# A change to a kernel

A Trainium2 kernel in raw Bass. Each change is traced through the code before it is run; then its result is given, and at the end why.

## The inputs

From the reference program:

~~~python
D_MODEL = 1024
BATCH = 1
SEQ = 256
DEPTH = 2
GRID_W = 64
CTX_LEN = 256
EPS = 1e-6
ROPE_BASE = 10000.0
QBLOCK = 128
N_MOD = 6
MLA_HEADS = 4
MLA_Q_RANK = 256
MLA_KV_RANK = 128
MLA_NOPE = 64
MLA_ROPE = 32
MLA_V = 64
MLA_SCALE = (MLA_NOPE + MLA_ROPE) ** -0.5
SWA_HEADS = 4
SWA_KV_HEADS = 2
SWA_HEAD_DIM = 64
SWA_WINDOW = 128
SWA_SCALE = SWA_HEAD_DIM ** -0.5
DIFF_HEADS = 4
DIFF_QK = 32
DIFF_V = 64
DIFF_SCALE = DIFF_QK ** -0.5
POOL_WINDOWS = (2, 4, 8, 16)
POOL_GROUP = 64
MIX_A = MLA_HEADS * MLA_V
MIX_B = SWA_HEADS * SWA_HEAD_DIM
MIX_C = DIFF_HEADS * DIFF_V
MIX_D = len(POOL_WINDOWS) * POOL_GROUP
D_MIX = MIX_A + MIX_B + MIX_C + MIX_D
IN_SIZES = (MLA_Q_RANK, MLA_KV_RANK, MLA_ROPE,
            SWA_HEADS * SWA_HEAD_DIM, SWA_KV_HEADS * SWA_HEAD_DIM, SWA_KV_HEADS * SWA_HEAD_DIM,
            2 * DIFF_HEADS * DIFF_QK, 2 * DIFF_HEADS * DIFF_QK, DIFF_HEADS * DIFF_V,
            MIX_D)
D_IN = sum(IN_SIZES)
N_EXPERT_GROUPS = 4
D_EXPERT = 512
def setup_inputs(seed: int = 0) -> dict:
    key = jax.random.key(seed)
    ks = jax.random.split(key, 24)
    f32 = jnp.float32
    def nrm(k, shape, scale):
        return jax.random.normal(k, shape, f32) * scale
    return {
        "x": nrm(ks[0], (BATCH, SEQ, D_MODEL), 1.0),
        "c": nrm(ks[1], (BATCH, D_MODEL), 1.0),
        "ctx": nrm(ks[2], (BATCH, CTX_LEN, D_MODEL), 1.0),
        "c_ctx": nrm(ks[3], (D_MODEL,), 1.0),
        "ada_w": nrm(ks[4], (DEPTH, D_MODEL, N_MOD * D_MODEL), 0.5 * D_MODEL ** -0.5),
        "ada_b": nrm(ks[5], (DEPTH, N_MOD * D_MODEL), 0.02),
        "norm_g": 1.0 + nrm(ks[6], (DEPTH, 4, D_MODEL), 0.05),
        "w_in": nrm(ks[7], (DEPTH, D_MODEL, D_IN), D_MODEL ** -0.5),
        "mla_q_gain": 1.0 + nrm(ks[8], (DEPTH, MLA_Q_RANK), 0.05),
        "mla_kv_gain": 1.0 + nrm(ks[9], (DEPTH, MLA_KV_RANK), 0.05),
        "mla_w_uq": nrm(ks[10], (DEPTH, MLA_Q_RANK, MLA_HEADS * (MLA_NOPE + MLA_ROPE)), MLA_Q_RANK ** -0.5),
        "mla_w_ukv": nrm(ks[11], (DEPTH, MLA_KV_RANK, MLA_HEADS * (MLA_NOPE + MLA_V)), MLA_KV_RANK ** -0.5),
        "swa_sink": nrm(ks[12], (DEPTH, SWA_HEADS), 0.5),
        "diff_lambda": nrm(ks[13], (DEPTH, 4, DIFF_QK), 0.1),
        "diff_subln": 1.0 + nrm(ks[14], (DEPTH, DIFF_V), 0.05),
        "pool_w": nrm(ks[15], (DEPTH, len(POOL_WINDOWS), POOL_GROUP, POOL_GROUP), POOL_GROUP ** -0.5),
        "pool_scale": 1.0 + nrm(ks[16], (DEPTH, MIX_D), 0.1),
        "w_out": nrm(ks[17], (DEPTH, D_MIX, D_MODEL), D_MIX ** -0.5),
        "router_gw": nrm(ks[18], (DEPTH, D_MODEL, N_EXPERT_GROUPS), D_MODEL ** -0.5),
        "router_gb": nrm(ks[19], (DEPTH, N_EXPERT_GROUPS), 0.01),
        "router_ew": nrm(ks[20], (DEPTH, D_MODEL, N_EXPERTS), D_MODEL ** -0.5),
        "router_eb": nrm(ks[21], (DEPTH, N_EXPERTS), 0.01),
        "exp_w_gu": nrm(ks[22], (DEPTH, N_EXPERTS, D_MODEL, 2 * D_EXPERT), D_MODEL ** -0.5),
        "exp_w_down": nrm(ks[23], (DEPTH, N_EXPERTS, D_EXPERT, D_MODEL), D_EXPERT ** -0.5),
    }
def setup_inputs(seed=0):
    import zlib
    import numpy as np
    out = dict(_drawn_inputs(seed))
    spreads = {}
    factors = {'mla_kv_gain': 8.0,
     'swa_sink': 64.0,
     'router_gb': 3.499,
     'diff_subln': 5.161,
     'router_eb': 5.585}
    for name, (base, spread) in spreads.items():
        noise = np.random.default_rng([zlib.crc32(name.encode()), seed]).standard_normal(out[name].shape)
        drawn = base * np.exp(spread * noise) if base else spread * noise
        out[name] = jnp.asarray(drawn.astype(out[name].dtype))
    for name, factor in factors.items():
        out[name] = (out[name] * factor).astype(out[name].dtype)
    return out
~~~

## The kernel

This version passes the check below. Parts that the changes do not touch are left out, as marked.

~~~python
import concourse.bass as bass
from concourse import mybir
from contextlib import ExitStack
import numpy as np
F32 = mybir.dt.float32
BF16 = mybir.dt.bfloat16
I32 = mybir.dt.int32
ALU = mybir.AluOpType
ACT = mybir.ActivationFunctionType
AX = mybir.AxisListType
ds = bass.ds
P = 128
D = 1024
KD = D // P
SEQ = 256
NTOK = 512
DEPTH = 2
GRID_W = 64
EPS = 1e-6
HEADS = 4
MLA_NOPE, MLA_ROPE, MLA_V = 64, 32, 64
MLA_QK = MLA_NOPE + MLA_ROPE
MLA_SCALE = MLA_QK ** -0.5
SWA_D, SWA_WINDOW = 64, 128
SWA_SCALE = SWA_D ** -0.5
DIFF_QK = 32
DIFF_SCALE = DIFF_QK ** -0.5
N_EXP, N_GRP, PER_GRP, F_EXP = 16, 4, 4, 512
BLK = 32
MORE = NTOK // BLK - 1
QUADS = P // BLK
MAXBLK = (2 * NTOK + N_EXP * (BLK - 1)) // BLK
COLS = MAXBLK + 3
LAM_INIT = [0.8 - 0.6 * float(np.exp(-0.3 * L)) for L in range(DEPTH)]
NEG = -1e30
LN_EXP = "natural_log_exp_and_others"
C_CQ, C_CKV, C_KR, C_BQ, C_BK, C_BV, C_DQ, C_DK, C_DV, C_U, C_END = (
    0, 256, 384, 416, 672, 800, 928, 1184, 1440, 1696, 1952)
IN_CHUNKS = [(C_CQ, C_BQ), (C_BQ, C_DQ), (C_DQ, C_DV), (C_DV, C_END)]
CST = {}
def constants():
    cols, parts = 0, []
    def put(name, a):
        nonlocal cols
        full = np.zeros((P, a.shape[1]), np.float32)
        full[:a.shape[0]] = a
        CST[name] = (cols, cols + a.shape[1])
        cols += a.shape[1]
        parts.append(full)
# ... lines 50 to 56 left out
    def rope(dim, start, stop):
        rows = SEQ // GRID_W
        row = np.repeat(np.arange(rows), GRID_W).astype(np.float32)
        col = np.tile(np.arange(GRID_W), rows).astype(np.float32)
        n = dim // 4
        inv = (10000.0 ** (-np.arange(n, dtype=np.float32) / n)).astype(np.float32)
        ang = np.concatenate([row[:, None] * inv, col[:, None] * inv], -1)
        c, s = np.ones((P, SEQ), np.float32), np.zeros((P, SEQ), np.float32)
        for b in range(start, stop, dim):
            for i in range(dim):
                c[b + i] = np.cos(ang[:, i % (dim // 2)])
                s[b + i] = np.sin(ang[:, i % (dim // 2)])
        return c, s
# ... lines 70 to 76 stand in the diff
        put("sin_" + name, s)
    t = np.arange(SEQ)
    inv_count = np.zeros((P, 2, SEQ), np.float32)
    for g, w in enumerate((2, 4, 8, 16)):
        cnt = np.minimum(t - w // 2 + w, SEQ) - np.maximum(t - w // 2, 0)
        inv_count[64 * (g % 2):64 * (g % 2) + 64, g // 2] = 1.0 / cnt
    put("inv_count", inv_count.reshape(P, -1))
    put("before", np.triu(np.ones((P, P)), 1) - 1.0)
    q, k = np.arange(P)[:, None], np.arange(SEQ)[None]
    put("band", np.concatenate([np.where(np.abs(k - q - P * i) <= SWA_WINDOW, 0.0, NEG) for i in range(2)], 1))
    put("earlier", np.tile((np.arange(4)[None, :] < np.arange(4)[:, None]).reshape(1, 16), (P, 1)))
    for layer, tiles in ((0, 4), (1, 2)):
        put(f"within{layer}", np.tile(np.arange(16 * tiles) % tiles > 0, (P, 1)))
    put("count", np.tile(np.arange(64), (P, 1)))
    put("quad", np.arange(P)[:, None] // BLK)
# ... lines 92 to 97 stand in the diff
CONSTANTS = constants()
class Marks:
    def __init__(self, nc, ctx, known):
        self.nc, self.ctx, self.known = nc, ctx, known
# ... lines 102 to 106 left out
    def mark(self, family, *keys, by=1):
        self.count[family] = self.count.get(family, 0) + by
        for key in keys:
            assert key not in self.where, key
            self.where[key] = (family, self.count[family])
        return self.sem(family), by
    def name(self, family, key):
        self.where[key] = (family, self.count[family])
    def at(self, *key):
        if self.known is None:
            return self.sem("unknown"), 1
        family, n = self.known.where[key]
        return self.sem(family), n
    def bank(self, *job):
        return (self.known or self).bank_of.get(job, 0)
def hybrid_block(nc, A, out, known=None):
    ctx = ExitStack()
    with ctx:
        M = Marks(nc, ctx, known)
        mark, at, sem = M.mark, M.at, M.sem
        def sb(name, shape, dt=F32):
            return ctx.enter_context(nc.sbuf_tensor(name, shape, dt))
        def scratch(name, shape, dt=F32):
# ... lines 130 to 139 left out
        R1 = sb("R1", [P, 4 * D])
# ... lines 141 to 143 left out
        def part(region, lo, n, s=None, **kw):
            a = region[:, lo:lo + n]
            return a.rearrange(s, **kw) if s else a
# ... lines 147 to 158 left out
        places = {name: [] for name, *_ in attention_places(NTOK)}
        for n in (NTOK, SEQ):
            o = 0
            for name, width, s, kw in attention_places(n):
                if (name, n) == ("dqz", NTOK):
                    places[name].append(part(W[1], 8 * D, width, s, **kw))
                    continue
                places[name].append(part(W[0], o, width, s, **kw))
                o += width
            assert o <= EXP_W
# ... lines 169 to 174 stand in the diff
        h_scaled = [part(R1, i * D, D) for i in range(2)]
        amp2_row, gate1_row = part(R1, 2 * D, D), part(R1, 3 * D, D)
        gate3_row = [part(W[0], s * D, D) for s in range(2)]
        ya = [part(R1 if i < 2 else spare_w, i % 2 * 2 * D, D) for i in range(4)]
        yb = [part(R1 if i < 2 else spare_w, (i % 2 * 2 + 1) * D, D) for i in range(4)]
        lat = sb("lat", [P, 4 * NTOK])
        cq = part(lat, 0, 2 * NTOK, "p (j t) -> p j t", j=2)
        ckv = part(lat, 2 * NTOK, NTOK)
        kr = part(lat, 3 * NTOK, NTOK)
        y_sb = [part(lat, i * 256, 256) for i in range(2)]
# ... lines 185 to 204 left out
        w_uq = sb("w_uq", [P, 2, 384])
# ... lines 206 to 255 left out
        RING, B_SUM, B_ADA = range(6), 6, 7
        def C(name, rows_=P):
            a, b = CST[name]
            return cst[0:rows_, a:b]
        ident = C("ident")
        inv_count = C("inv_count").rearrange("p (j t) -> p j t", j=2)
# ... lines 262 to 265 left out
        def streams_of(n):
            return [(lo, lo + SEQ) for lo in range(0, n, SEQ)]
        def tiles(L):
# ... lines 269 to 275 stand in the diff
        def turned(L, u):
            return probT[u % (2 if units(L)[u][0] == "diff" else 4)]
        def turned_before(L, u):
# ... lines 279 to 282 left out
        def units(L):
            return [(kind, qt, h) for kind in KINDS for qt in range(q_tokens(L) // P) for h in range(HEADS)]
# ... lines 285 to 288 left out
        def rows_at(L):
            return 2 * (len(units(L)) // 3) - 2
        TILES = {"cq0": (0, 0), "cq1": (P, 0), "ckv": (C_CKV, 1), "kr": (C_KR, 1), "bk": (C_BK - C_BQ, 1), "bq0": (0, 0),
# ... lines 292 to 305 stand in the diff
        n_stage0 = len(items)
        stage1 = [(("in", 1, 0), 3), (("in", 1, 1), 4), (("in", 1, 2), 5), (("ada", 1, 4), 1), (("ada", 1, 5), 2),
                  (("ada", 1, 6), 0), (("ada", 1, 7), 2), (("in", 1, 3), 3), (("ada", 1, 8), 0), (("ada", 1, 9), 4),
                  (("ada", 1, 10), 0), (("ada", 1, 11), 4), (("out", 1, 0), 3), (("out", 1, 1), 5)]
        items += [it for it, _ in stage1]
# ... lines 311 to 341 left out
        def _(pe):
# ... lines 343 to 349 left out
            def take(*job, banks=RING):
                bank = min(banks, key=lambda x: taken.get(x, -1))
                reuse(bank, ("read",) + job)
                M.bank_of[job] = bank
                return psum[:, bank, :]
# ... lines 355 to 360 left out
            def ada_item(S, it):
                _, L, i = it
# ... lines 363 to 386 left out
            def project(L):
                S, nq = f"pe_in{L}", q_tokens(L)
                def tile(name, w, t, lo, hi):
                    col, _ = TILES[name]
# ... lines 391 to 407 left out
                for c, names in enumerate((("cq0", "cq1", "ckv", "kr"), ("bk", "bv", "bq0", "bq1"),
# ... lines 409 to 412 left out
                    if c == 0 and L:
                        for name in ("cq0", "cq1"):
                            tile(name, w, take(name, L), 0, SEQ).then_inc(*mark(S, ("filled", name, L)))
                        turn_combined("pe_comb1", L, 1)
                        t = {name: take(name, L) for name in ("ckv", "kr")}
                        for lo in (0, SEQ):
                            for name in ("ckv", "kr"):
                                mm = tile(name, w, t[name], lo, lo + SEQ)
                                if lo:
                                    used = [("used", item_no[it])] if name == "kr" else []
                                    mm.then_inc(*mark(S, ("filled", name, L), *used))
                        continue
                    for name in names:
                        t = take(name, L)
                        if name in VALUES:
                            width, tts = VALUES[name]
                            col = (C_BV - C_BQ) if name == "bv" else 0
# ... lines 430 to 436 left out
                        mm.then_inc(*mark(S, ("filled", name, L), *used))
# ... lines 438 to 450 left out
            def rotate(S, L, name, x, kind, lo, hi):
                pe.wait_ge(*at("tile", L, name))
                t = take("rot", L, name)
                r = C("rot_" + kind)
                nc.tensor.matmul(t[lo:hi, 0:SEQ], r[lo:hi, lo:hi], x, start=True, stop=True)\
                    .then_inc(*mark(S, ("filled", "rot", L, name)))
            def latent_projections(L):
                S, nq = f"pe_lat{L}", q_tokens(L)
                pe.wait_ge(*at("const"))
                for name in ("kr", "bk", "bq0", "bq1"):
                    x, kind, lo, hi = ROPES[L][name]
                    rotate(S, L, name, x, kind, lo, hi)
                if L:
# ... lines 464 to 475 stand in the diff
                    nc.tensor.matmul(t[0:MLA_NOPE, :], w_ukv[:, h * P:h * P + MLA_NOPE], ckv, start=True, stop=True)\
                        .then_inc(*mark(S, ("filled", "ka", L, h)))
                wv = w_ukv[:, :].rearrange("p (h c) -> p h c", h=HEADS)[:, :, MLA_NOPE:P]
                for j in range(2):
                    t = take("va", L, j)
                    for i in range(2):
                        tt = 2 * j + i
# ... lines 483 to 491 stand in the diff
                ring = range(B_ADA if L == 0 else 8)
                def scores(u):
                    kind, qt, h = U[u]
                    nk = NTOK if qt < 2 else SEQ
# ... lines 496 to 502 stand in the diff
                        nc.tensor.matmul(t[:, 0:nk], qas[L][0:MLA_QK, h, qs], kas[L][0:MLA_QK, h, keys], start=True, stop=True)\
                            .then_inc(*mark(S, ("filled", "s", L, u, 0)))
                    elif kind == "swa":
                        if qt == 0 and h == 0:
                            pe.wait_ge(*at("q_zero", L))
                            pe.wait_ge(*at("roped", L, "bq1"))
                        t = take("s", L, u, 0, banks=ring)
                        local = qt < 2
                        if local:
                            nc.tensor.matmul(t[:, 0:SEQ], bqz[L][:, h, qs], bks[L][:, 0:SEQ], start=True, stop=False)
# ... lines 513 to 515 left out
                        mm.then_inc(*mark(S, ("filled", "s", L, u, 0)))
                    else:
                        if qt == 0 and h == 0:
                            pe.wait_ge(*at("dq_split", L, 1))
                            pe.wait_ge(*at("roped", L, "dk1"))
                        j = h // 2
                        for v in range(2):
                            t = take("s", L, u, v, banks=ring)
                            nc.tensor.matmul(t[:, 0:nk], dqs[L][:, j, 2 * (h % 2) + v, qs], dks[L][:, j, keys],
                                             start=True, stop=True).then_inc(*mark(S, ("filled", "s", L, u, v)))
                def turn(u):
# ... lines 527 to 531 left out
                    mm.then_inc(*mark(S, ("filled", "pT", L, u)))
                def pair_values(u):
# ... lines 534 to 546 left out
                    mm.then_inc(*mark(S, ("filled", "o", L, u - 1), ("filled", "o", L, u)))
                def values(u):
# ... lines 549 to 557 left out
                    t = take("o", L, u, banks=spare(ring))
                    for i in range(n):
                        mm = nc.tensor.matmul(t[:, 0:64], turned(L, u)[:, i, :], dvs[L][:, k0 + i, h * 64:h * 64 + 64], start=(i == 0), stop=(i == n - 1))
                    mm.then_inc(*mark(S, ("filled", "o", L, u)))
                per = len(U) // 3
                for i in range(len(U) + AHEAD + 1):
                    if i < len(U):
                        scores(i)
                    if AHEAD <= i < len(U) + AHEAD:
# ... lines 567 to 575 stand in the diff
                        nc.tensor.transpose(t[0:64, 0:P], row_src[:, :], ident).then_inc(*mark(S, ("filled", "rowT", L)))
                        pe.wait_ge(*at("rt_ab", L))
                        t = take("rt_c", L, banks=ring)
                        for k in range(KD):
                            mm = nc.tensor.matmul(t[:, 0:40], ones[:, :], w_rtb[:, k, :, :], start=(k == 0), stop=(k == KD - 1))
                        mm.then_inc(*mark(S, ("filled", "rt_c", L)))
                    if i in merged_at(L):
                        merge_diff(L, merged_at(L)[i], ring)
                    if i == 2 * per + AHEAD + 4:
                        for j in range(2):
                            pe.wait_ge(*at("dg", L, j))
                            t = take("pool", L, j, banks=ring)
                            nc.tensor.matmul(t[:, 0:nq], w_pool[:, j, :], dgs[L][:, j, 0:nq], start=True, stop=True)\
                                .then_inc(*mark(S, ("filled", "pool", L, j)))
# ... lines 590 to 600 left out
            def merge_diff(L, q, banks=range(8)):
                pe.wait_ge(*at("om", L, "diff", q))
# ... lines 603 to 605 left out
                mm.then_inc(*mark(f"pe_mix{L}", ("filled", "mT", L, "diff", q)))
# ... lines 607 to 665 left out
                nc.tensor.matmul(t[:, 0:n], C("before"), chosen[:, 0:n], start=True, stop=False)
# ... lines 667 to 689 left out
                            pe.wait_ge(sem(f"w_{('lo', 'hi')[k // 4]}{place}"), landed)
# ... lines 691 to 731 left out
            def turn_combined(S, L, s):
                for tt in (2 * s, 2 * s + 1):
                    pe.wait_ge(*at("xs", L, tt))
                for kk in range(KD // 2):
# ... lines 736 to 741 left out
                    mm.then_inc(*mark(S, ("filled", "yT", L, s, kk)))
# ... lines 743 to 746 left out
            for k in range(KD):
# ... lines 748 to 750 left out
                mm.then_inc(*mark(S0, ("filled", "x0", k)))
# ... lines 752 to 756 left out
            nc.tensor.transpose(t[:, P:P + 96], bias_rows[0:96, :], ident[0:96, 0:96])\
                .then_inc(*mark(S0 + "_vec", ("filled", "vec")))
# ... lines 759 to 762 left out
            for L in range(DEPTH):
# ... lines 764 to 767 left out
                latent_projections(L)
                mix(L)
                project_out(L)
# ... lines 771 to 777 stand in the diff
            eng.wait_ge(*at("pads"))
            for g in range(4):
                lo = 64 * (g % 2)
                eng.dma_start(w_pool[lo:lo + 64, g // 2, lo:lo + 64], A["pool_w"][L, g])\
                    .then_inc(*mark(S, *([("small_w", L)] if g == 3 else []), by=16))
        def read(eng, *job):
            eng.wait_ge(*at("filled", *job))
            return psum[:, M.bank(*job), :]
        @block.scalar
        def _(act):
# ... lines 788 to 794 left out
            def finish_rstd(S, tag, last, span, width, free, bank=B_SUM):
# ... lines 796 to 802 left out
                a(rstd[:, lo:hi], rstd[:, lo:hi], ACT.Exp, scale=-0.5).then_inc(*mark(S, ("rstd", tag)))
            def norm_stats(L, tt, junk):
# ... lines 805 to 807 left out
                a(rs[:, 28, tt:tt + 1], rs[:, 26, tt:tt + 1], ACT.Ln, scale=1.0 / D, bias=C("eps")).then_inc(*mark(S, ("x_ln", L, tt)))
                act.wait_ge(*at("x_ln", L, tt))
                a(rs[:, 29, tt:tt + 1], rs[:, 28, tt:tt + 1], ACT.Exp, scale=-0.5).then_inc(*mark(S, ("x_rstd", L, tt)))
            def half_stats(S, key, col, tt, src, between=None):
# ... lines 812 to 816 left out
                a(c[1], c[0], ACT.Identity, scale=1.0 / D, bias=C("eps")).then_inc(*mark(S, (key, "part")))
                a(rstd[:, :], src(1), ACT.Square, accum_out=c[2]).then_inc(*mark(S, (key, "sq", 1)))
                act.wait_ge(*at(key, "sq", 1))
                a(c[3], c[2], ACT.Ln, scale=1.0 / D, bias=c[1]).then_inc(*mark(S, (key, "ln")))
                act.wait_ge(*at(key, "ln"))
                a(c[4], c[3], ACT.Exp, scale=-0.5).then_inc(*mark(S, (key, "rstd")))
            def modulate_combined(L, s):
                S = f"act_mod{L}{s}"
                act.wait_ge(*at("amp", L, 0))
                for kk in range(KD // 2):
                    src = read(act, "yT", L, s, kk)
                    for i in range(2):
                        k = 2 * kk + i
                        a(hT[:, k, s * SEQ:(s + 1) * SEQ], src[:, i * SEQ:(i + 1) * SEQ], ACT.Identity,
                          scale=amp[L][:, 0, k, s:s + 1], bias=mod[L][:, k, s:s + 1])\
                            .then_inc(*mark(S, ("h", L, s, k), *([("read", "yT", L, s, kk)] if i else [])))
            def copy(S, dst, job, n=NTOK, lo=0, hi=P, scale=1.0, keys=()):
                src = read(act, *job)[lo:hi, 0:n]
                a(dst, src, ACT.Copy, scale=scale).then_inc(*mark(S, ("read", *job), *keys))
            def project(L):
                S, nq = f"act_in{L}", q_tokens(L)
# ... lines 838 to 841 left out
                for j in range(2):
                    act.wait_ge(*at("read", f"cq{j}", L))
# ... lines 844 to 846 left out
                for g in range(4):
                    keys = [("read", "kr", L), ("tile", L, "kr")] if g == 3 else []
                    a(kr[64:96, g * P:(g + 1) * P], src[MLA_ROPE * g:MLA_ROPE * (g + 1), 0:P], ACT.Copy).then_inc(*mark(S, *keys))
                if L:
                    act.wait_ge(*at("used", item_no[("ada", 1, 4)]))
                copy(S, bks[L], ("bk", L), keys=[("tile", L, "bk")])
                finish_rstd(S, ("cq", L), 1, (0, nq), 256, ("ckvn", L - 1) if L else None)
                square(S, ("ckv", L), 0, ckv, NTOK, 0)
                copy(S, bvs[L][:, :, :].rearrange("p t c -> p (t c)"), ("bv", L), keys=[("v", L, "swa")])
                for j in range(2):
                    src = read(act, f"bq{j}", L)
                    for b in range(2 if nq > SEQ else 0):
                        a(bqz[L][64 * b:64 * b + 64, 2 * b + j, SEQ:nq], src[64 * b:64 * b + 64, SEQ:nq], ACT.Copy, scale=SWA_SCALE)
                    a(bqs[L][:, j, :], src[:, 0:SEQ], ACT.Copy, scale=SWA_SCALE)\
                        .then_inc(*mark(S, ("read", f"bq{j}", L), ("tile", L, f"bq{j}")))
# ... lines 862 to 869 stand in the diff
                         keys=[("v", L, "diff")] if j else [])
                for j in range(2):
                    if L == 0:
# ... lines 873 to 876 left out
                    ns = nq // SEQ
                    a(up[j][:, 0:ns, 16:16 + SEQ], src[:, 0:nq].rearrange("p (s t) -> p s t", s=ns), ACT.Copy)\
                        .then_inc(*mark(S, ("read", f"u{j}", L)))
            def latent_projections(L):
# ... lines 881 to 893 stand in the diff
                per = len(U) // 3
                def softmax(u):
                    kind, qt, h = U[u]
                    nk = NTOK if qt < 2 else SEQ
                    act.wait_ge(*at("nmax", L, u))
                    if u > AHEAD:
                        act.wait_ge(*at("filled", "pT", L, u - AHEAD - 1))
                    if u >= 8:
                        act.wait_ge(*at(*(("read", "o") if U[u - 8][0] == "diff" else ("prob",)), L, u - 8))
# ... lines 903 to 912 left out
                def probs_out(u):
# ... lines 914 to 916 left out
                    if turned_before(L, u) >= 0:
                        act.wait_ge(*at("filled", "o", L, turned_before(L, u)))
# ... lines 919 to 1046 left out
            def rest_of_loads():
                with nc.allow_non_contiguous_dma(reason="small vectors"):
                    _, lo = CST["soon"]
# ... lines 1050 to 1088 left out
        def _(v):
            tt_, ts, stt = nc.vector.tensor_tensor, nc.vector.tensor_scalar, nc.vector.scalar_tensor_tensor
            red = nc.vector.tensor_reduce
            def ada_rows(S, L, r):
# ... lines 1093 to 1096 left out
                if (L, r) != (0, 0):
                    v.wait_ge(*at("filled", "adaT", *((L, r - 1) if r else (L - 1, 2))))
                nc.vector.tensor_copy(ada_sb[:, :], psum[:, B_ADA, :]).then_inc(*mark(S, ("ada_sb", L, r)))
            def ada_fold(S, L, r):
                for k in range(KD):
# ... lines 1102 to 1106 left out
                    if k == 0:
                        ts(ada_acc, w, c, None, ALU.mult).then_inc(*mark(S, ("fold", L, r, k)))
# ... lines 1109 to 1112 left out
            def ada_columns(S, L, r):
                t = read(v, "adaT", L, r).rearrange("p (q g c) -> p q g c", q=4, g=4)
                for q in range(4):
                    dst = mod[L][:, r * 16:(r + 1) * 16, :].rearrange("p (g q) s -> p q g s", q=4)[:, q, :, :]
                    b = ada_bT[:, L * 48 + r * 16:L * 48 + (r + 1) * 16].rearrange("p (g q) -> p q g", q=4)[:, q, :]
                    ins = tt_(dst, t[:, q, :, 0:2], b.unsqueeze(2).to_broadcast([P, 4, 2]), ALU.add)
                ins.then_inc(*mark(S, ("read", "adaT", L, r)))
# ... lines 1120 to 1125 left out
                    tt_(amp[L][:, 1, :, :], mod[L][:, 16:24, :], gains(1), ALU.mult).then_inc(*mark(S, ("amp", L, 1)))
                else:
                    tt_(amp[L][:, 3, :, :], mod[L][:, 40:48, :], gains(3), ALU.mult)
                    stt(amp[L][:, 2, :, :], mod[L][:, 32:40, :], 1.0, gains(2), ALU.add, ALU.mult).then_inc(*mark(S, ("amp", L, 2)))
# ... lines 1130 to 1136 stand in the diff
                v.wait_ge(*at("read", "rot", L, name))
                v.wait_ge(*at("x_cos", L, name))
                if name[:2] == "bq":
                    for b in range(2):
                        r = slice(64 * b, 64 * b + 64)
                        ins = tt_(bqz[L][r, 2 * b + int(name[2]), 0:SEQ], rope_c[i][r, :], rope_s[i][r, :], ALU.add)
                    ins.then_inc(*mark(S, ("roped", L, name)))
                else:
                    tt_(x, rope_c[i][lo:hi, :], rope_s[i][lo:hi, :], ALU.add).then_inc(*mark(S, ("roped", L, name)))
            def latents(L):
                S, nq = f"v_lat{L}", q_tokens(L)
                v.wait_ge(*at("rstd", ("cq", L)))
                for j in range(2):
                    stt(cq[:, j, 0:nq], cq[:, j, 0:nq], vecT[:, 64 + 2 * L + j:65 + 2 * L + j], rstd[:, 0:nq], ALU.mult, ALU.mult)\
# ... lines 1151 to 1153 left out
                if L:
                    ada_rows(S, 1, 1)
                    ada_fold(S, 1, 2)
# ... lines 1157 to 1166 stand in the diff
            def rope_late(S, L, name):
                rope(S, L, name)
                if name[:2] == "dq":
# ... lines 1170 to 1176 stand in the diff
                    ins.then_inc(*mark(S, ("dq_split", L, j)))
            def mix(L):
                S = f"v_mix{L}"
                U, nq = units(L), q_tokens(L)
                per = len(U) // 3
                def maxima(u):
# ... lines 1183 to 1185 left out
                    if u >= 8:
                        v.wait_ge(*at("read", "s", L, u - 8, 1 if U[u - 8][0] == "diff" else 0))
                        if U[u - 8][0] == "swa":
                            v.wait_ge(*at("sink", L, u - 8))
                    for j in range(2 if kind == "diff" else 1):
                        ins = red(s_[:, j:j + 1], read(v, "s", L, u, j)[:, 0:nk], AX.X, ALU.max, negate=True)
                    if kind == "swa":
                        ins.then_inc(*mark(S, ("smax", L, u)))
                        v.wait_ge(*at("smax", L, u))
                        ins = tt_(s_[:, 0:1], s_[:, 0:1], neg_sink[:, L * 4 + h:L * 4 + h + 1], ALU.min)
                    ins.then_inc(*mark(S, ("nmax", L, u)))
                def weigh(u):
# ... lines 1198 to 1200 left out
                    v.wait_ge(*at("read", "s", L, u, 1 if kind == "diff" else 0))
# ... lines 1202 to 1213 left out
                    if kind != "diff":
                        v.wait_ge(*at("rinv", L, u))
                        p = prob[u % (AHEAD + 1)][:, 0:nk]
                        ts(p, p, s_[:, 7:8], None, ALU.mult).then_inc(*mark(S, ("prob", L, u)))
# ... lines 1218 to 1225 left out
                for i in range(len(U) + AHEAD + 2):
# ... lines 1227 to 1236 left out
                        outputs(i - AHEAD - 2)
                    for q in range(tiles(L)):
                        if i == diff_out(L, q):
# ... lines 1240 to 1247 stand in the diff
                    if L == 0 and i - 1 in ADA_TURN:
                        ada_columns(S, *ADA_TURN[i - 1])
                diff_norm(L, tiles(L) - 1)
            def diff_sums(L, q):
                S = f"v_mix{L}"
                if q == 0:
                    v.wait_ge(*at("filled", "o", L, 2 * (len(units(L)) // 3) - 1))
# ... lines 1255 to 1258 left out
                red(dstat[:, q, 0:4], tmp.rearrange("p (h c) -> p h c", h=HEADS), AX.X, ALU.add).then_inc(*mark(S, ("dsum", L, q)))
            def diff_norm(L, q):
# ... lines 1261 to 1263 left out
                tt_(o_, o_, dstat[:, q, 8:12].unsqueeze(2).to_broadcast([P, HEADS, 64]), ALU.mult).then_inc(*mark(S, ("on", L, q)))
                v.wait_ge(*at("on", L, q))
                tt_(o_, o_, subln[:, L, :].unsqueeze(1).to_broadcast([P, HEADS, 64]), ALU.mult).then_inc(*mark(S, ("om", L, "diff", q)))
            def add_out(L):
# ... lines 1268 to 1282 left out
                    nc.vector.tensor_copy(hT[:, 4:8, tt * P:(tt + 1) * P], src).then_inc(*mark(S, ("read", "xt", L, tt, 1), ("xT", L, tt, 1)))
                def scale(tt):
# ... lines 1285 to 1289 left out
                def logits(tt):
                    v.wait_ge(*at("read", "rt_c", L))
                    v.wait_ge(*at(("x2", L, tt), "rstd"))
                    dst = lg[:, 0:20 * n].rearrange("p (g t j) -> p g t j", g=5, t=n)[:, :, tt, :]
# ... lines 1294 to 1305 left out
            def route(L):
# ... lines 1307 to 1357 left out
                for off, src in ((T_NB, nb32[:, 1:17]), (T_START, start32[:, 0:16]), (T_CUM, start32[:, 1:17]), (T_TOTAL, start32[:, 16:17])):
                    ins = ts(tabs[L][:, off:off + src.shape[1]], src, 1.0 / BLK, None, ALU.mult)
# ... lines 1360 to 1410 left out
            def combine(L):
# ... lines 1412 to 1418 left out
                def add_to_x(tt):
# ... lines 1420 to 1423 left out
                    dst = x_tok[:, tt, :] if L == 0 else ya[tt]
# ... lines 1425 to 1437 left out
            def shared_rows():
# ... lines 1439 to 1444 left out
                for L in range(DEPTH):
                    ins = tt_(dlp[:, L, :, :], d[:, L, :, 0, :], d[:, L, :, 1, :], ALU.mult)
# ... lines 1447 to 1450 left out
                for L in range(DEPTH):
                    ins = stt(neg_lam[:, L:L + 1], dlp[:, L, 1, 0:1], -LAM_INIT[L], dlp[:, L, 0, 0:1], ALU.add, ALU.subtract)
# ... lines 1453 to 1456 left out
            ts(c_t[:, :, :], c_t[:, :, :], 1.0, None, ALU.add).then_inc(*mark(S0, ("c1",)))
# ... lines 1458 to 1471 left out
            nc.vector.tensor_copy(ada_bT[:, :], t[:, P:P + 96]).then_inc(*mark(S0, ("read", "vec")))
# ... lines 1473 to 1479 left out
            v.wait_ge(*at("const"))
            nc.vector.tensor_copy(band[:, :], C("band"))
            nc.vector.tensor_copy(ident16[:, :], ident).then_inc(*mark("v_band", ("band",)))
            for L in range(DEPTH):
                if L:
                    v.wait_ge(*at("filled", "yT", 1, 0, KD // 2 - 1))
# ... lines 1486 to 1495 left out
        def _(g_):
            gt = nc.gpsimd.tensor_tensor
            def zero_queries(L):
                g_.wait_ge(*at("filled", "ckv", L))
                if L:
                    g_.wait_ge(*at("used", item_no[("ada", 1, 4)]))
                nc.gpsimd.memset(bqz[L][64:P, 0:2, :], 0.0)
# ... lines 1503 to 1509 stand in the diff
                    if n:
                        g_.wait_ge(*at("x_cos", L, order[n - 1]))
                    if n >= 2:
                        g_.wait_ge(*at("roped", L, order[n - 2]))
                    gt(rope_c[n % 2][lo:hi, :], x, C("cos_" + kind)[lo:hi, :], ALU.mult).then_inc(*mark(S, ("x_cos", L, name)))
            def pooling(L, j):
                S, ns = f"g_pool{L}", q_tokens(L) // SEQ
                n = [0]
                def step(ins, *keys):
                    n[0] += 1
                    ins.then_inc(*mark(S, ("pstep", L, j, n[0]), *keys))
# ... lines 1521 to 1524 left out
                if j == 0:
                    g_.wait_ge(*at("x_cos", L, "dk1"))
# ... lines 1527 to 1538 left out
            def vectors(L):
                S = f"g_vec{L}"
                g_.wait_ge(*at("amp", L, 2))
                if L:
                    g_.wait_ge(*at("filled", "rowT", L - 1))
# ... lines 1544 to 1548 left out
                if L:
                    g_.wait_ge(*at("filled", "lg", L - 1, tiles(L - 1) - 1))
                for s in range(2):
                    gt(w_rta[:, s, :, :], w_rt[:, :, :], amp[L][:, 2, :, s].unsqueeze(2).to_broadcast([P, KD, 20]), ALU.mult)
                    ins = gt(w_rtb[:, :, s, :], w_rt[:, :, :], mod[L][:, 24:32, s].unsqueeze(2).to_broadcast([P, KD, 20]), ALU.mult)
                ins.then_inc(*mark(S, ("rt_ab", L)))
# ... lines 1555 to 1560 left out
            def route(L):
# ... lines 1562 to 1568 left out
                for tt in range(nt):
# ... lines 1570 to 1576 left out
                    dst = h_out.rearrange("p (a k r) -> p k a r", a=QUADS, k=KD)
# ... lines 1578 to 1640 left out
        def _(sp):
            def load(n):
# ... lines 1643 to 1647 left out
                dst = staged(it) if it[0] != "ada" else stage[buf].rearrange("p (k c) -> p k c", k=2)
                sp.dma_start(dst, stage_source(it)).then_inc(*mark(f"dma_stage{buf}", ("staged", n), by=16))
            DONE = {"lo": "lo_done", "hi": "gu_done", "dn": "y_done"}
            def load_piece(L, e, place, piece):
# ... lines 1652 to 1655 left out
                dst = pieces[place][piece].rearrange("p (k n) -> p k n", k=4)
# ... lines 1657 to 1688 left out
                sp.wait_ge(*at("filled", "lg", L, tiles(L) - 1))
# ... lines 1690 to 1712 left out
def kernel(**inputs):
# ... lines 1714 to 1725 left out
    _, counts = build(None)
    nc, _ = build(counts)
    r = _run(nc, [arrays], core_ids=[0])
    return r.results[0]["out_0_dram"]
~~~

## The check

Each version is built for the chip and then run in the instruction-level simulator with its race detector on. The run must end, and the outputs must be finite and agree with the reference within bounds. A version can fail by a data race, a semaphore race, a deadlock, NaN or inf, wrong values, a read of memory that it has not written, or a refusal by the build. The simulator fills memory that was never written with NaN and refuses most reads of bytes that still belong to an earlier tile.

## Change 1, to the kernel above

~~~diff
--- before.py
+++ after.py
@@ -70,7 +70,7 @@
     put("ident", np.eye(P))
     put("eps", np.full((P, 1), EPS))
     CST["soon"] = (0, cols)
-    for name, dim, a, b in (("mla", MLA_ROPE, MLA_NOPE, MLA_QK), ("swa", SWA_D, 0, P), ("diff", DIFF_QK, 0, P)):
+    for name, dim, a, b in (("swa", SWA_D, 0, P), ("diff", DIFF_QK, 0, P)):
         put("rot_" + name, rot(dim, a, b))
         c, s = rope(dim, a, b)
         put("cos_" + name, c)
@@ -92,6 +92,7 @@
     for layer, tiles in ((0, 4), (1, 2)):
         put(f"token{layer}", QUADS * np.tile(np.arange(P)[:, None] + P * np.arange(tiles)[None], (1, 2)))
     put("quarter", np.arange(P)[:, None] // DIFF_QK == np.arange(4)[None])
+    put("quarter_scaled", (np.arange(P)[:, None] // DIFF_QK == np.arange(4)[None]) * DIFF_SCALE)
     CST["loaded"] = (0, cols)
     put("zeros", np.zeros((P, D // 2)))
     return np.concatenate(parts, 1)
@@ -169,6 +170,7 @@
         qas, kas, vas, bks, bqs, bqz, dks, bvs, dvs, dgs, dqs = places.values()
         prob = [part(R1, i * NTOK, NTOK) for i in range(3)] + [part(spare_w, 0, NTOK)]
         prob2 = part(R1, 3 * NTOK, NTOK)
+        qr = part(R1, 2 * NTOK, NTOK)
         rope_c = [part(R1, 6 * NTOK + i * SEQ, SEQ) for i in range(2)]
         rope_s = [part(R1, 7 * NTOK + i * SEQ, SEQ) for i in range(2)]
         ada_acc = part(R1, 0, 2 * D)
@@ -269,7 +271,7 @@
             return q_tokens(L) // P
         K_SOME, K_DIFF = (0, 1, 2, 3, 6, 7), (4, 5)
         AHEAD = 3
-        ROPED_LATE = {3: "dq0", 4: "dk0", 5: "dq1", 6: "dk1"}
+        ROPED_LATE = [{4: "dq0", 8: "dk0", 12: "dq1", 16: "dk1"}, {3: "dq0", 4: "dk0", 5: "dq1", 6: "dk1"}]
         KINDS = ("mla", "swa", "diff")
         def uses(place):
             return len(range(place, N_EXP, 3))
@@ -292,14 +294,12 @@
                  "bq1": (0, 0), "dq0": (0, 0), "dq1": (P, 0), "dk0": (C_DK - C_DQ, 1), "dk1": (C_DK - C_DQ + P, 1),
                  "u0": (C_U - C_DV, 0), "u1": (C_U - C_DV + P, 0)}
         VALUES = {"bv": (P, range(4)), "dv0": (256, range(2)), "dv1": (256, range(2, 4))}
-        ROPES = [{"kr": (kr[64:96, 0:SEQ], "mla", 64, 96), "bk": (bks[L][:, 0:SEQ], "swa", 0, P)} for L in range(DEPTH)]
+        ROPES = [{"kr": (kr[64:96, 0:SEQ], "diff", 64, 96), "qr": (qr[:, 0:SEQ], "diff", 0, P), "bk": (bks[L][:, 0:SEQ], "swa", 0, P)} for L in range(DEPTH)]
         for L in range(DEPTH):
             for j in range(2):
                 ROPES[L][f"bq{j}"] = (bqs[L][:, j, 0:SEQ], "swa", 0, P)
                 ROPES[L][f"dq{j}"] = (dqs[L][:, j, 0, 0:SEQ], "diff", 0, P)
                 ROPES[L][f"dk{j}"] = (dks[L][:, j, 0:SEQ], "diff", 0, P)
-            for i in range(HEADS):
-                ROPES[L][f"qa{i}"] = (qas[L][0:MLA_QK, i, 0:SEQ], "mla", 0, MLA_QK)
         items = [("ada", 0, i) for i in range(4)] + [("in", 0, i) for i in range(3)]
         items += [("ada", 0, 4), ("in", 0, 3)] + [("ada", 0, i) for i in range(5, 12)] + [("ada", 1, i) for i in range(4)]
         items += [("out", 0, i) for i in range(2)]
@@ -464,12 +464,11 @@
                     ada_turn(S, 1, 2)
                 pe.wait_ge(*at("small_w", L))
                 pe.wait_ge(*at("cqn", L))
-                for h in range(HEADS):
-                    t = take("qa", L, h)
+                for col, job in ((2 * P, ("qr", L)), (0, ("qn", L, 0)), (P, ("qn", L, 1))):
+                    t = take(*job)
                     for j in range(2):
-                        mm = nc.tensor.matmul(t[0:MLA_QK, 0:nq], w_uq[:, j, h * MLA_QK:(h + 1) * MLA_QK], cq[:, j, 0:nq],
-                                              start=(j == 0), stop=(j == 1))
-                    mm.then_inc(*mark(S, ("filled", "qa", L, h)))
+                        mm = nc.tensor.matmul(t[:, 0:nq], w_uq[:, j, col:col + P], cq[:, j, 0:nq], start=(j == 0), stop=(j == 1))
+                    mm.then_inc(*mark(S, ("filled", *job)))
                 pe.wait_ge(*at("ckvn", L))
                 for h in range(HEADS):
                     t = take("ka", L, h)
@@ -483,9 +482,8 @@
                         mm = nc.tensor.matmul(t[:, i * 256:(i + 1) * 256], ckv[:, tt * P:(tt + 1) * P], wv,
                                               start=True, stop=True)
                     mm.then_inc(*mark(S, ("filled", "va", L, j)))
-                for name in ("qa0", "qa1", "qa2", "qa3"):
-                    x, kind, lo, hi = ROPES[L][name]
-                    rotate(S, L, name, x, kind, lo, hi)
+                x, kind, lo, hi = ROPES[L]["qr"]
+                rotate(S, L, "qr", x, kind, lo, hi)
             def mix(L):
                 S = f"pe_mix{L}"
                 U, nq = units(L), q_tokens(L)
@@ -496,7 +494,7 @@
                     keys, qs = slice(NTOK - nk, NTOK), slice(qt * P, (qt + 1) * P)
                     if kind == "mla":
                         if qt == 0:
-                            pe.wait_ge(*at("roped", L, f"qa{h}"))
+                            pe.wait_ge(*at("qr_out", L, h))
                             pe.wait_ge(*at("ka", L, h))
                             pe.wait_ge(*at("kr_out", L, h))
                         t = take("s", L, u, 0, banks=ring)
@@ -567,9 +565,9 @@
                         turn(i - AHEAD)
                     if i > AHEAD:
                         values(i - AHEAD - 1)
-                    if i in ROPED_LATE:
-                        x, kind, lo, hi = ROPES[L][ROPED_LATE[i]]
-                        rotate(S, L, ROPED_LATE[i], x, kind, lo, hi)
+                    if i in ROPED_LATE[L]:
+                        x, kind, lo, hi = ROPES[L][ROPED_LATE[L][i]]
+                        rotate(S, L, ROPED_LATE[L][i], x, kind, lo, hi)
                     if i == rows_at(L):
                         pe.wait_ge(*at("row_src", L))
                         t = take("rowT", L, banks=ring)
@@ -771,7 +769,11 @@
                 route(L)
                 experts(L)
         def small_weights(eng, L, S):
-            eng.dma_start(w_uq[:, :, :], A["mla_w_uq"][L].rearrange("(j p) n -> p j n", p=P)).then_inc(*mark(S, by=16))
+            for j in range(2):
+                src = A["mla_w_uq"][L].rearrange("(j p) (h c) -> p j h c", p=P, h=HEADS)[:, j, :, :]
+                for at_col, lo, hi in ((0, 0, MLA_NOPE), (2 * P, MLA_NOPE, MLA_QK)):
+                    dst = w_uq[:, j, at_col:at_col + HEADS * (hi - lo)].rearrange("p (h c) -> p h c", h=HEADS)
+                    eng.dma_start(dst, src[:, :, lo:hi]).then_inc(*mark(S, by=16))
             eng.dma_start(w_ukv[:, :], A["mla_w_ukv"][L]).then_inc(*mark(S, by=16))
             eng.dma_start(w_rt[:, :, 0:4], A["router_gw"][L].rearrange("(k p) n -> p k n", p=P)).then_inc(*mark(S, by=16))
             eng.dma_start(w_rt[:, :, 4:20], A["router_ew"][L].rearrange("(k p) n -> p k n", p=P)).then_inc(*mark(S, by=16))
@@ -862,8 +864,13 @@
                 finish_rstd(S, ("ckv", L), 0, (0, NTOK), 128, ("cqn", L))
                 if L:
                     act.wait_ge(*at("used", item_no[("ada", 1, 7)]))
+                else:
+                    act.wait_ge(*at("const"))
                 for j in range(2):
-                    copy(S, dqs[L][:, j, 0, 0:nq], (f"dq{j}", L), nq, scale=DIFF_SCALE, keys=[("tile", L, f"dq{j}")])
+                    src = read(act, f"dq{j}", L)
+                    for c in range(4 if nq > SEQ else 0):
+                        a(dqs[L][:, j, c, SEQ:nq], src[:, SEQ:nq], ACT.Copy, scale=C("quarter_scaled")[:, c:c + 1])
+                    copy(S, dqs[L][:, j, 0, 0:SEQ], (f"dq{j}", L), SEQ, scale=DIFF_SCALE, keys=[("tile", L, f"dq{j}")])
                     copy(S, dks[L][:, j, :], (f"dk{j}", L), keys=[("tile", L, f"dk{j}")])
                 for j in range(2):
                     copy(S, dvs[L][:, 2 * j:2 * j + 2, :].rearrange("p t c -> p (t c)"), (f"dv{j}", L),
@@ -881,13 +888,24 @@
                 S, nq = f"act_lat{L}", q_tokens(L)
                 if L:
                     act.wait_ge(*at("used", item_no[("ada", 1, 10)]))
-                for h in range(HEADS):
-                    copy(S, qas[L][0:MLA_QK, h, 0:nq], ("qa", L, h), nq, hi=MLA_QK, scale=MLA_SCALE, keys=[("tile", L, f"qa{h}")])
+                src = read(act, "qr", L)
+                for h in range(HEADS if nq > SEQ else 0):
+                    a(qas[L][64:96, h, SEQ:nq], src[MLA_ROPE * h:MLA_ROPE * (h + 1), SEQ:nq], ACT.Copy, scale=MLA_SCALE)
+                a(qr[:, 0:SEQ], src[:, 0:SEQ], ACT.Copy, scale=MLA_SCALE).then_inc(*mark(S, ("read", "qr", L), ("tile", L, "qr")))
+                for j in range(2):
+                    src = read(act, "qn", L, j)
+                    for b in range(2):
+                        keys = [("read", "qn", L, j)] if b else []
+                        a(qas[L][0:MLA_NOPE, 2 * j + b, 0:nq], src[64 * b:64 * b + 64, 0:nq], ACT.Copy, scale=MLA_SCALE).then_inc(*mark(S, *keys))
                 for h in range(HEADS):
                     copy(S, kas[L][0:MLA_NOPE, h, :], ("ka", L, h), hi=MLA_NOPE, keys=[("ka", L, h)])
                 for j in range(2):
                     copy(S, vas[L][:, 2 * j:2 * j + 2, :].rearrange("p t c -> p (t c)"), ("va", L, j),
                          keys=[("v", L, "mla")] if j else [])
+                for name, dst, src in (("kr", kas[L], [kr[64:96, :]] * HEADS), ("qr", qas[L], [qr[MLA_ROPE * h:MLA_ROPE * (h + 1), 0:SEQ] for h in range(HEADS)])):
+                    act.wait_ge(*at("roped", L, name))
+                    for h in range(HEADS):
+                        a(dst[64:96, h, 0:src[h].shape[1]], src[h], ACT.Copy).then_inc(*mark(S, (name + "_out", L, h)))
             def mix(L):
                 S = f"act_mix{L}"
                 U, nq = units(L), q_tokens(L)
@@ -1130,7 +1148,7 @@
             roped = []
             def rope(S, L, name):
                 x, kind, lo, hi = ROPES[L][name]
-                i = len(roped) % 2
+                i = sum(layer == L for layer, _ in roped) % 2
                 roped.append((L, name))
                 t = read(v, "rot", L, name)[lo:hi, 0:SEQ]
                 tt_(rope_s[i][lo:hi, :], t, C("sin_" + kind)[lo:hi, :], ALU.mult).then_inc(*mark(S, ("read", "rot", L, name)))
@@ -1157,10 +1175,7 @@
                     ada_columns(S, 1, 1)
                     ada_rows(S, 1, 2)
                 rope(S, L, "kr")
-                v.wait_ge(*at("roped", L, "kr"))
-                for h in range(HEADS):
-                    nc.vector.tensor_copy(kas[L][64:96, h, :], kr[64:96, :]).then_inc(*mark(S, ("kr_out", L, h)))
-                for name in ("bk", "bq0", "bq1", "qa0", "qa1", "qa2", "qa3"):
+                for name in ("bk", "bq0", "bq1", "qr"):
                     rope(S, L, name)
                     if L and name == "bq1":
                         ada_columns(S, 1, 2)
@@ -1170,7 +1185,7 @@
                     j, nq = int(name[2]), q_tokens(L)
                     v.wait_ge(*at("roped", L, name))
                     for c in (1, 2, 3, 0):
-                        ins = ts(dqs[L][:, j, c, 0:nq], dqs[L][:, j, 0, 0:nq], C("quarter")[:, c:c + 1], None, ALU.mult)
+                        ins = ts(dqs[L][:, j, c, 0:SEQ], dqs[L][:, j, 0, 0:SEQ], C("quarter")[:, c:c + 1], None, ALU.mult)
                         if c == 3:
                             ins.then_inc(*mark(S, ("dq_rest", L, j)))
                             v.wait_ge(*at("dq_rest", L, j))
@@ -1240,8 +1255,8 @@
                             diff_sums(L, q)
                         if i == diff_out(L, q) + 2:
                             diff_norm(L, q)
-                    if i in ROPED_LATE:
-                        rope_late(S, L, ROPED_LATE[i])
+                    if i in ROPED_LATE[L]:
+                        rope_late(S, L, ROPED_LATE[L][i])
                     if L == 0 and ADA_ITEM.get(i - 1, (0, 0))[1] % 4 == 3:
                         la, ia = ADA_ITEM[i - 1]
                         ada_rows(S, la, ia // 4)
@@ -1503,7 +1518,7 @@
                 nc.gpsimd.memset(bqz[L][0:64, 2:4, :], 0.0).then_inc(*mark(f"g_rope{L}", ("q_zero", L)))
             def cosines(L):
                 S = f"g_rope{L}"
-                order = ["kr", "bk", "bq0", "bq1", "qa0", "qa1", "qa2", "qa3", "dq0", "dk0", "dq1", "dk1"]
+                order = ["kr", "bk", "bq0", "bq1", "qr", "dq0", "dk0", "dq1", "dk1"]
                 for n, name in enumerate(order):
                     x, kind, lo, hi = ROPES[L][name]
                     g_.wait_ge(*at("tile", L, name))
~~~

### Trace

1. The hunks in order:
- `constants()`: the `mla` rope tables go (P + 2·SEQ = 640 columns), and `quarter_scaled` comes in (4 columns) before `CST["loaded"]`.
- `qr`: a new name for R1 columns 1024..1535, the bytes of `prob[2]`.
- `ROPED_LATE`: per layer; layer 0 now at i = 4, 8, 12, 16.
- `ROPES`: `kr` uses the `diff` tables, `qr` is added, `qa0..3` go.
- PE: four `qa` matmul groups become `qr`, `qn0`, `qn1`; one rotation instead of four; scores wait on `qr_out`.
- `small_weights`: `w_uq` regrouped by four DMAs.
- ACT project: dq columns SEQ..nq split with a pointer scale, and a wait on `const` at layer 0.
- ACT latents: qr/qn evacuation, then `kr_out` and `qr_out` copies.
- DVE: rope parity per layer, `kr_out` copies removed, dq split narrowed to 0:SEQ.
- GpSimd: `order` has 9 names.

2. Does `kr` get the right table? DIFF_QK = MLA_ROPE = 32. `rope(dim, 0, P)` repeats the angles in blocks of 32, so rows 64:96 hold the old values, and `r[64:96, 64:96]` is one whole block. For `qr`, rows 32h..32h+31 are head h, one block each. Scaling by MLA_SCALE before a linear rotation is harmless. The tables shrink by 636 columns net, so space closes.

3. Weight layout. `src` is `[p, h, c]` with h = 4, c = 96. Columns c 0:64 go to 64h, c 64:96 go to 256+32h, for j = 0, 1; together they fill 384 columns. `qr` reads 256..383, `qn0` 0..127 (heads 0, 1), `qn1` 128..255 (heads 2, 3). Evacuation sends rows 64b of `qn` j to head 2j+b, which matches. Each DMA adds 16 and `small_w` is named on the last DMA of the sequence, so its wait takes the full total. The last dims are contiguous. The layer-1 overwrite guard lies in left-out lines.

4. Are bytes of `qas` and `kas` written before the scores? ACT writes rows 64:96 SEQ:nq straight from PSUM at layer 0, rows 0:64 for all nq, then after `roped qr` rows 64:96 of 0:SEQ. At layer 1 nq = 256, so the first loop is empty and the last one covers all. `kas` rows 64:96 get all 512 columns from `kr` after `roped kr`. PE waits `qr_out` and `kr_out` for each h at qt = 0. These are the last ACT writes for that head, and the Trainium skill states that ScalarE's queue is strict FIFO. Moves between partitions 32h and 64 start on 32-partition boundaries, as the existing `kr` copy does.

5. Does `qr` collide with `prob[2]`? GpSimd reads `qr` for `x_cos`, PE for the rotation, and DVE overwrites it only after waiting on both. ACT then reads rows 32h. The first write of `prob[2]` is softmax(2) on ACT, after `nmax` 2, which needs scores 2 and hence `qr_out` 2. The read for h = 3 is issued earlier on ACT than softmax(0), and DVE reaches `nmax` 2 only after `weigh(0)` has waited for softmax(0)'s read of the scores, so ACT's wait on `nmax` 2 closes it. `prob2` starts at column 1536 and `rope_c` at 3072.

6. Does `qr` collide with `ada_acc` (R1 0..2047) or the old `yb[0]` (1024..2047)? At layer 1 ACT writes `qr` after `filled qr`. PE issues that matmul after `ada_turn(S, 1, 2)`, whose input `ada_rows(S, 1, 2)` supplies after the fold has been contracted; the contraction itself is in left-out lines. `turn_combined` also precedes it on PE and waits `xs` for every tile, so the combine reads lie behind it. The Trainium skill gives matmuls start and completion in program order, so `filled qr` covers those PE reads.

7. PSUM keys. Jobs `("qr", L)` and `("qn", L, j)` pair with ACT marks `("read", "qr", L)` and `("read", "qn", L, j)`, each on the last reader. The rotation's job is `("rot", L, "qr")`, a separate key. No double mark arises.

8. Deadlock in the latents? PE order: four rotations, qr, qn0, qn1, ka×4, va×2, rot qr. ACT drains qr, qn, ka, va in that order and waits `roped kr` only afterwards. DVE reaches rope `kr` with inputs already issued; `roped qr` needs `tile qr`, marked early by ACT, and `x_cos qr`. At layer 1 `ada_columns(S, 1, 2)` sits before rope `qr` and needs a turn that PE issues before qr. No cycle.

9. Rope buffers. GpSimd uses n % 2; DVE now counts within the layer. Both orders are kr, bk, bq0, bq1, qr, dq0, dk0, dq1, dk1: indices 0..8, parities 0,1,0,1,0,1,0,1,0. With an odd count of 9 a global count would have slipped at layer 1; the per-layer sum removes that. The `roped order[n-2]` wait still guards the reuse.

10. Late ropes. At layer 0 per = 16, diff scores start at i = 32, and dk1 is roped at 16. PE and DVE index the same dict. GpSimd pooling waits `x_cos dk1`, while PE asks for `dg` at i = 39. Layer 1 keeps 3..6 with diff at 16. The PE rotation and DVE rope stay at the same places in their iterations, and each bank a rotation takes was last used iterations earlier. No new cycle is seen.

11. dq split. ACT writes c = 0..3, columns SEQ..nq, with row masks times DIFF_SCALE; c = 0 column range 0:SEQ is written by `copy`, roped, then split by DVE. Writes are disjoint. `tile dq` comes last on ACT, and the chain tile → rot → roped → `dq_split` 1 reaches PE. Earlier writing of c = 1..3 goes into W[1] 8D..12D; the old code already wrote 512-column pieces at 8D and 8D+2048 in the same phase, leaving no 2048-wide gap for a weight buffer between them. The pointer scale is a [P,1] SBUF operand, which the Trainium skill allows for ACTIVATE.

12. The `const` wait on ACT: does ACT itself issue that load later? `rest_of_loads` stands in the scalar block and its call is left out; it carries the `const` load. ACT's wait on `const` stands inside `project(0)`, so the call has to come before `project(0)`, which is likely.

13. Forecast: nothing printed fails. The riskiest new access is `qr` sharing R1 with `prob[2]`, closed by `act.wait_ge(*at("roped", L, name))` and by ACT's wait on `nmax` 2. What remains is left-out lines that might name a removed key or guard, such as the reload of `w_uq`.

Verdict before the run: it passes the check (chance of passing: 80 in 100).

### Result

The version passed the check. It also gave the right result on a Trainium2 chip.

## Why change 1 passed

A near version failed with a data race:

~~~text
RaceCondition: Single-core race (core 0)
READ(R1) without proper synchronization with prior op WRITE(R1) which is Pool instruction #164, but this READ is only synchronized with Pool instructions through #163.
Prior Instruction I-8123 :  PL TensorTensor wait:S[g_rope1]>=2 out=[dt.float32@R1_set+3328:[[4096, 128], [1, 256]]] in=[dt.float32@weights0_set+4096:[[12288, 128], [1, 256]], dt.float32@cst_set+257:[[2758, 128], [1, 256]]] op=AluOpType.mult  update:S[g_rope1]++1
[cut]
~~~

From that version to this one:

~~~diff
--- before.py
+++ after.py
@@ -1149,5 +1149,5 @@
             def rope(S, L, name):
                 x, kind, lo, hi = ROPES[L][name]
-                i = len(roped) % 2
+                i = sum(layer == L for layer, _ in roped) % 2
                 roped.append((L, name))
                 t = read(v, "rot", L, name)[lo:hi, 0:SEQ]
~~~

The easiest place to break was the pairing of `rope_c` buffers between two engines. GpSimd fills `rope_c[n % 2]`, with `n` restarting at 0 in each layer. DVE reads `rope_c[i]` after waiting for the `x_cos` mark of the same name. Replacing `qa0` to `qa3` by `qr` cuts `order` from 12 names to 9, an odd count. `i = sum(layer == L for layer, _ in roped) % 2` restarts with the layer, so both sides agree.

The near version keeps `len(roped) % 2`. Layer 0 adds 9 entries, so at layer 1 DVE takes buffer 1 for `kr`, while GpSimd put `kr` in buffer 0.

The message fits. R1 offset 3328 is 6·512 + 256, which is `rope_c[1]`. The `cst` offset 257 is 128 + 1 + 128, the start of `cos_swa`, so the write is the one for `bk`, n = 1, at layer 1. The read is covered only through Pool instruction #163, likely the `kr` product; the reader, not named, is likely DVE's rope add for `kr`. It would also take the wrong buffer's contents (not run).

Deciding rule, from the code: a wait on `x_cos` covers that name's product and the earlier ones, not the next name's product in the other buffer. The former 12 names kept a running count even at the layer boundary.

The trace in hindsight. The forecast was right. Step 9 decided it: it recounted the 9 names, gave parities 0,1,0,1,0,1,0,1,0 and foresaw that "a global count would have slipped at layer 1", which the near version's message shows. Step 5's closing of `qr` against `prob[2]` also holds: softmax(2) waits for `nmax` 2, which DVE marks only after it has waited for softmax(0), and ACT issues softmax(0) after the `qr` copies.



Steps 3, 6, 12 and 13 rested on left-out lines: the guard on reloading `w_uq`, the contraction that reads `ada_acc`, the place of the `rest_of_loads` call, and possible uses of removed keys. The passing run settles these for the simulator, and the correct chip result agrees. Step 11's layout of `dqs` in W[1] also depends on shapes not printed.

To carry over. When a change alters how many names pass through a two-buffer exchange between engines, recount both sides' parity across the layer boundary: a running count and a count restarted per layer agree only while each layer adds an even number.
